# A change to a kernel

A Trainium2 kernel in Tile. Each change is traced through the code before it is run; then its result is given, and at the end why.

## The inputs

From the reference program:

~~~python
D_MODEL = 1024
BATCH = 1
SEQ = 512
DEPTH = 1
N_META = 16
BLOCK_Q = 128
DIFF_HEADS = 8
DIFF_HEAD_DIM = 64
DIFF_V_DIM = 2 * DIFF_HEAD_DIM
DIFF_QK = DIFF_HEADS * 2 * DIFF_HEAD_DIM
DIFF_WIDTH = DIFF_HEADS * DIFF_V_DIM
SB_HEADS = 16
SB_HEAD_DIM = 64
SB_WIDTH = SB_HEADS * SB_HEAD_DIM
IN_SIZES = [DIFF_QK, DIFF_QK, DIFF_WIDTH, DIFF_WIDTH,
            SB_WIDTH, SB_WIDTH, SB_WIDTH, SB_WIDTH,
            D_MODEL, D_MODEL]
IN_OFFSETS = [int(v) for v in np.cumsum(IN_SIZES)[:-1]]
N_IN = int(sum(IN_SIZES))
DN_ALPHA = (2.0 * DEPTH) ** 0.25
DN_BETA = (8.0 * DEPTH) ** -0.25
LN_EPS = 1e-5
RMS_EPS = 1e-5
kernel_name = 'hybrid_diffattn_stickbreaking_gated_merge'
_drawn_inputs = setup_inputs
def setup_inputs(seed: int = 0) -> dict:
    key = jax.random.key(seed)
    ks = jax.random.split(key, 14)
    f32 = jnp.float32
    x = jax.random.normal(ks[0], (BATCH, SEQ, D_MODEL), f32)
    meta_tokens = jax.random.normal(ks[1], (N_META, D_MODEL), f32)
    emb_ln_g = 1.0 + 0.02 * jax.random.normal(ks[2], (D_MODEL,), f32)
    emb_ln_b = 0.02 * jax.random.normal(ks[3], (D_MODEL,), f32)
    col_scale = np.concatenate([np.full((n,), DN_BETA if i in (2, 6) else 1.0, np.float32)
                                for i, n in enumerate(IN_SIZES)])
    w_in = jax.random.normal(ks[4], (DEPTH, D_MODEL, N_IN), f32) * (D_MODEL ** -0.5) * jnp.asarray(col_scale)
    b_gate = 0.01 * jax.random.normal(ks[5], (DEPTH, 2, D_MODEL), f32)
    diff_lambda = 0.1 * jax.random.normal(ks[6], (DEPTH, 4, DIFF_HEAD_DIM), f32)
    diff_subln_g = 1.0 + 0.02 * jax.random.normal(ks[7], (DEPTH, DIFF_V_DIM), f32)
    w_br_diff = jax.random.normal(ks[8], (DEPTH, DIFF_WIDTH, D_MODEL), f32) * (DIFF_WIDTH ** -0.5) * DN_BETA
    w_br_sb = jax.random.normal(ks[9], (DEPTH, SB_WIDTH, D_MODEL), f32) * (SB_WIDTH ** -0.5) * DN_BETA
    w_out = jax.random.normal(ks[10], (DEPTH, D_MODEL, D_MODEL), f32) * (D_MODEL ** -0.5) * DN_BETA
    ln_g = 1.0 + 0.02 * jax.random.normal(ks[11], (DEPTH, D_MODEL), f32)
    ln_b = 0.02 * jax.random.normal(ks[12], (DEPTH, D_MODEL), f32)
    return {'x': x, 'meta_tokens': meta_tokens, 'emb_ln_g': emb_ln_g, 'emb_ln_b': emb_ln_b,
            'w_in': w_in, 'b_gate': b_gate, 'diff_lambda': diff_lambda, 'diff_subln_g': diff_subln_g,
            'w_br_diff': w_br_diff, 'w_br_sb': w_br_sb, 'w_out': w_out, 'ln_g': ln_g, 'ln_b': ln_b}
def setup_inputs(seed=0):
    import zlib
    import numpy as np
    out = dict(_drawn_inputs(seed))
    spreads = {}
    factors = {'meta_tokens': 4.293,
     'emb_ln_g': 2.765,
     'emb_ln_b': 2.734,
     'b_gate': 34.679,
     'diff_lambda': 5.519,
     'diff_subln_g': 34.807,
     'ln_g': 7.984,
     'ln_b': 8.168}
    for name, (base, spread) in spreads.items():
        noise = np.random.default_rng([zlib.crc32(name.encode()), seed]).standard_normal(out[name].shape)
        drawn = base * np.exp(spread * noise) if base else spread * noise
        out[name] = __import__('jax').numpy.asarray(drawn.astype(out[name].dtype))
    for name, factor in factors.items():
        out[name] = (out[name] * factor).astype(out[name].dtype)
    return out
~~~

## The kernel

This version passes the check below. Parts that the changes do not touch are left out, as marked.

~~~python
from contextlib import ExitStack
import concourse.bass as bass
import concourse.tile as tile
from concourse import mybir
from concourse.bass import ds, ts
from concourse.masks import make_identity
from concourse._compat import with_exitstack
F32 = mybir.dt.float32
F32R = mybir.dt.float32r
BF16 = mybir.dt.bfloat16
AF = mybir.ActivationFunctionType
ALU = mybir.AluOpType
PSUM = bass.MemoryType.PSUM
P = 128
D = 1024
KT = D // P
S = 512
M = 16
L = M + S
NB = S // P
H2 = L // 2
EPS = 1e-5
LAM_INIT = 0.8 - 0.6
DN_ALPHA = 2.0 ** 0.25
NKEY = [M + P * (i + 1) for i in range(NB)]
AOFF = [0, 256, 640, 1152]
AW = 1792
ZOFF = [0, 144, 416, 816]
ZW = 1344
# ... lines 30 to 37 stand in the diff
def hybrid_block_kernel(ctx: ExitStack, tc: tile.TileContext, x, meta, emb_g, emb_b, w_in, b_gate,
                        diff_lambda, subln_g, w_br_d, w_br_s, w_out, ln_g, ln_b, out):
    nc = tc.nc
    v, s, g, pe = nc.vector, nc.scalar, nc.gpsimd, nc.tensor
    w_in = w_in[0].rearrange("(k p) n -> p k n", p=P)
    w_br_d = w_br_d[0].rearrange("(k p) n -> p k n", p=P)
    w_br_s = w_br_s[0].rearrange("(k p) n -> p k n", p=P)
    w_out = w_out[0].rearrange("(k p) n -> p k n", p=P)
    const = ctx.enter_context(tc.tile_pool(name="const", bufs=1))
    hpool = ctx.enter_context(tc.tile_pool(name="hT", bufs=1))
    wpool = ctx.enter_context(tc.tile_pool(name="w", bufs=3))
    ypool = ctx.enter_context(tc.tile_pool(name="y", bufs=1))
    gpool = ctx.enter_context(tc.tile_pool(name="g", bufs=6))
    dram = ctx.enter_context(tc.tile_pool(name="dram", bufs=1, space=bass.MemoryType.DRAM))
    early = ExitStack()
    apool = early.enter_context(tc.tile_pool(name="a", bufs=3))
    pj = ctx.enter_context(tc.tile_pool(name="pj", bufs=3, space=PSUM))
    psc = ctx.enter_context(tc.tile_pool(name="psc", bufs=2, space=PSUM))
    ptp = ctx.enter_context(tc.tile_pool(name="ptp", bufs=2, space=PSUM))
    pav = ctx.enter_context(tc.tile_pool(name="pav", bufs=1, space=PSUM))
    UNITS = [("d", h) for h in range(8)] + [("s", p) for p in range(8)]
    seq = [("qd", 0), ("qd", 1), ("kd", 0), ("vd", 0)]
    for u, (kind, n) in enumerate(UNITS):
        if u + 1 < len(UNITS):
            other, i = UNITS[u + 1]
# ... lines 63 to 70 stand in the diff
    items, names, loads = [], [], []
    for n, (kind, i) in enumerate(seq):
        if kind in ("BD", "BS", "wd", "ws"):
            if kind[0] == "B":
                tiles = [(w_br_d if kind == "BD" else w_br_s)[:, :, ts(2 * i + m, P)] for m in range(2)]
            else:
                tiles = [w_in[:, :, ds(COL[x + kind[1]] + i * P, P)] for x in "kv"]
            (a11, a12), (a21, a22) = [[w[:, ts(k, 4)] for k in range(2)] for w in tiles]
            ring = "rawa" if kind[0] == "B" else "rawk"
            o = len(loads)
            if ring == "rawa":
                loads += [(a11, None, "raw"), (a21, (a11,), ring), (a21, (a22,), ring), (a12, None, "raw"), (a22, None, "raw")]
                items += [o, o + 1, (o + 2, o), o + 3, o + 2, o + 4, (None, o + 3)]
            else:
                loads += [(a11, None, "raw"), (a21, (a11,), ring), (a21, (a22, a11), ring), (a12, None, "raw"),
                          (a21, (a22,), ring), (a22, None, "raw")]
                items += [o, o + 1, o + 2, o + 3, o + 4, o + 5, (o + 2, o + 3)]
        elif n < 4:
            items += [None, None]
        else:
            c = COL[kind] + i * P
            items += [len(loads), len(loads) + 1]
            loads += [(w_in[:, ts(k, 4), c:c + P], None, "raw") for k in range(2)]
        names += [(kind, i)] * (len(items) - len(names))
    for c in range(2):
        loads += [(w_out[:, k, ts(c, 512)], None, "raw") for k in range(KT)]
    WOUT = len(loads) - 2 * KT
    left = [0] * len(loads)
    for item in items:
        for l in item if isinstance(item, tuple) else [item]:
# ... lines 101 to 104 left out
    raw0 = ypool.tile([P, 4, KT, P], F32, tag="ys", name="raw0")
    raws, second, split, sums, later = {}, {}, [], {}, []
    rings = {"raw": (6, []), "rawk": (5, []), "rawa": (4, [])}
    sum_loads, other_loads = [[l for l, x in enumerate(loads) if (x[2] == "rawk") == y] for y in (True, False)]
    state = {"h": 0, "n": 0, "ahead": 4}
    pools = {"raw": wpool}
    def first_load(n):
        kind, i = seq[n]
        nc.sync.dma_start(raw0[:, n], w_in[:, :, ds(COL[kind] + i * P, P)])
    def fetch(most=99):
        for order in (sum_loads, other_loads):
            while order and most:
# ... lines 117 to 123 left out
                if more is not None:
# ... lines 125 to 127 left out
                    else:
                        for n in range(len(more)):
                            later.append((state["n"] + 3 + 3 * n, lambda l=l: added(l)))
                        later.sort(key=lambda x: x[0])
                raws[l] = raw
                log.append(order.pop(0))
                most -= 1
    def added(l):
        if second.get(l):
            placed(second[l].pop(0), ORDERED[3:])
# ... lines 138 to 148 left out
    def hi(h):
        assert len(split) == h
        item = items[h]
        assert not second.get(item)
        raw = raw0[:, h // 2, ts(h % 2, 4)] if item is None else sums.pop(h) if isinstance(item, tuple) else raws[item]
        wh, wl = [wpool.tile([P, 4, P], F32R, tag=w, name=w, bufs=6) for w in ("wh", "wl")]
        split.append((raw, wh, wl))
        s.copy(wh, raw)
# ... lines 157 to 171 left out
    def take(kind, i, count=2):
        h = state["h"]
        assert names[h:h + count] == [(kind, i)] * count, (names[h:h + count], kind, i)
# ... lines 175 to 185 left out
    def placed(work, engines=ORDERED):
        ins = nc.cur_bb.bb.instructions
        n = len(ins)
        work()
        for e in engines:
            new = next((i for i in ins[n:] if i.engine == e), None)
            old = next((ins[m] for m in range(n - 1, max(n - 400, 0), -1) if ins[m].engine == e), None)
            if new is not None and old is not None:
                follow(new, old)
    def keep_order(first, engines=ORDERED):
        before = {}
# ... lines 197 to 246 left out
    hTh = hpool.tile([P, KT, 48 + L], F32R, tag="hTh", name="hTh")[:, :, 48:]
    hTl = hpool.tile([P, KT, 48 + L], F32R, tag="hTl", name="hTl")[:, :, 48:]
# ... lines 249 to 269 left out
    def rstd(i, shift=False):
# ... lines 271 to 273 left out
        if shift:
            nmr[i] = rp.tile([P, 1], F32, tag="nmr", name="nmr")
            g.tensor_tensor(nmr[i], mv[:, 0:1], negone, op=ALU.mult)
            g.tensor_tensor(nmr[i], nmr[i], rs, op=ALU.mult)
    def norm_s(i, o):
        s.activation(xns[i][:, o], xts[i][:, o], AF.Identity, scale=xrs[:, i:i + 1], bias=nmr[i])
    def norm_v(i, o):
        v.tensor_scalar(xns[i][:, o], xts[i][:, o], xmv[:, i, 0:1], xrs[:, i:i + 1], op0=ALU.subtract, op1=ALU.mult)
# ... lines 282 to 284 left out
    A0 = [[apool.tile([P, S], F32R, tag=f"A{c}", name=f"A{c}") for c in range(2)] for n in range(2)]
# ... lines 286 to 289 left out
    def q_lo(n):
        for c, own, _ in reversed(HEADS):
            v.scalar_tensor_tensor(A0[n][c][HI], pss[n][own], 0.125, A0[n][0][own].bitcast(F32), op0=ALU.mult,
# ... lines 293 to 299 left out
    def pair_of(name, dtype=F32, n=L):
# ... lines 301 to 307 left out
    def scaled(b, k, eng=s):
# ... lines 309 to 311 left out
        else:
            v.tensor_scalar(o, i, cols[:, k:k + 1], cols[:, 8 + k:9 + k], op0=ALU.mult, op1=ALU.add)
    def query(n, o, w, k):
        pe.matmul(pss[n][:, ds(o, w)], raw0[:, n, k, :], hF[k][:, ds(M + o, w)], start=(k == 0), stop=(k == KT - 1))
    HALF = slice(M, M + 256), slice(M + 256, L)
    def high(half, k, copy):
        copy(hTh[:, k, HALF[half]], hF[k][:, HALF[half]])
# ... lines 319 to 328 left out
    def norm0():
        norm_v(0, X0)
        norm_s(0, X1)
        s.copy(cols[:, :16], av0[:, :16])
    def mnorm():
        v.tensor_scalar(mn, mt, mmv[:, 0:1], mrs, op0=ALU.subtract, op1=ALU.mult)
# ... lines 335 to 340 left out
    def meta():
        o = hM
        tmv = tm[:, :KT * M].rearrange("p (k m) -> p k m", k=KT)
        v.tensor_tensor(o, tmv, cols[:, 0:8].unsqueeze(2).to_broadcast([P, KT, M]), op=ALU.mult)
# ... lines 345 to 352 left out
    def lam0():
        for c in range(2):
            v.tensor_tensor_reduce(lscr, lamb[:, 2 * c, :], lamb[:, 2 * c + 1, :], 1.0, 0.0, ALU.mult, ALU.add,
# ... lines 356 to 360 left out
    steps = dict(a=scaled, d=lambda b, k: scaled(b, k, v), x=lambda b, k: query(0, P * b, P, k),
                 y=lambda h, k: query(1, 256 * h, 256, k), s=lambda h, k: high(h, k, s.copy),
                 h=lambda h, k: high(h, k, v.tensor_copy), l=low, N=norms, S=stat)
    steps["t"] = lambda i, j: turn(i, tps[i // 2], range(2 * j, 2 * j + 2))
    steps["F"] = fill
    steps["H"], steps["L"] = lambda n, c: hi(2 * n + c), lambda n, c: lo(2 * n + c)
    words = dict(lam0=lam0, lam1=lam1, lam2=lam2, hm=lambda: s.copy(hTh[:, :, :M], hM), lm=low_meta, norm0=norm0, mnorm=mnorm, mturn=mturn, meta=meta, more=more_banks,
                 m0=lambda: stats(4, 0), m1=lambda: stats(4, 1), mr=lambda: rstd(4))
    def order(text):
        for step in text.split():
            if step in words:
                words[step]()
            else:
                steps[step[0]](*map(int, step[1:]))
# ... lines 375 to 387 left out
    s.copy(cols[:, 16:33], tm[:, 128:145])
    s.mul(g08, cols[:, 32:33], 1.0 - LAM_INIT)
    start.close()
    def proj_tok(res, kind, i):
        n = take(kind, i)
        ps = pj.tile([P, 512], F32, tag="pj", name="ps")
        for k in range(KT):
            if k % 4 == 0:
                prep(n + k // 4 + state["ahead"])
            _, wh, wl = split[n + k // 4]
            pe.matmul(ps, wh[:, k % 4, :], hTh[:, k, M:], start=(k == 0), stop=False)
            pe.matmul(ps, wh[:, k % 4, :], hTl[:, k, M:], start=False, stop=False)
            pe.matmul(ps, wl[:, k % 4, :], hTh[:, k, M:], start=False, stop=(k == KT - 1))
            if k < KT - 1:
                yield 0.64
        res.append(ps)
    def proj_pos(res, kind, i):
        n = take(kind, i)
        for c in range(2):
            ps = pj.tile([P, 512], F32, tag="pj", name="ps")
            if n > 4:
                prep(n + c + state["ahead"])
            for k in range(KT):
                _, wh, wl = split[n + k // 4]
                for m, (a, b) in enumerate(((wh, hTh), (wh, hTl), (wl, hTh))):
                    pe.matmul(ps[:, :H2], a[:, k % 4, :], b[:, k, ts(c, H2)], start=(k == 0 and m == 0),
                              stop=(k == KT - 1 and m == 2))
                if k < KT - 1:
                    yield 0.33
            res.append(ps)
            if c == 0:
                yield 0.33
    def gate(n, j, y, store=None):
        res = []
        yield from proj_tok(res, "g" + n, j)
        sg = gpool.tile([P, S], F32, tag="sg", name="sg")
        s.activation(sg, res[0], AF.Sigmoid)
        v.tensor_tensor(sg, res[0], sg, op=ALU.mult)
        y = y()
        g.tensor_tensor(y, sg, y, op=ALU.mult)
# ... lines 428 to 433 stand in the diff
        yield from proj_tok(res, "m" + "ds"[c], j)
        if t is None:
            t = gpool.tile([P, S], F32, tag="sg", name=f"sm{c}")
        s.activation(t, res[0], AF.Sigmoid, bias=cols[:, 16 + 8 * c + j:17 + 8 * c + j])
        sm[c, j] = t
        yield 0.64
    def run(proj, steps=()):
        steps, now = sorted(steps, key=lambda x: x[0]), 0.0
        for part in proj:
            for dt in part:
                now += dt
                while steps and steps[0][0] <= now:
                    steps.pop(0)[1]()
        for _, step in steps:
            step()
    with tc.tile_pool(name="att", bufs=1) as ap:
        apads = []
        for n in range(2):
            a = ap.tile([P, AW], F32, name=f"apad{n}")
            for i in range(NB):
                g.memset(a[:, AOFF[i] + NKEY[i]:(AOFF + [AW])[i + 1]], 0.0)
            apads.append(a)
        tails = {}
        v4d = ap.tile([P, P], F32R, name="v4d")
        v4s = ap.tile([P, 4, 64], F32R, name="v4s")
        for n in ("d", 0, 1):
            tails[n] = (v4d if n == "d" else v4s[:, 2 * n:2 * n + 2].rearrange("p c d -> p (c d)"),
                        ap.tile([P, 32], F32R, name=f"a4{n}"))
        for t in (v4d, v4s, *(tails[n][1] for n in tails)):
            g.memset(t.bitcast(F32), 0.0)
        E = [ap.tile([P, ZW], F32, name=f"e{c}") for c in range(2)]
        diag, staged = [], []
        K = [ap.tile([P, 2, L], F32R, name=f"k{c}") for c in range(2)]
        for c in range(2):
            g.memset(K[c][HI, 1, :].bitcast(F32), 0.0)
        def stage_q(unit, kind, n):
            res = []
            yield from proj_tok(res, "q" + kind, n)
            ps = res[0]
            A = [apool.tile([P, S], F32R, tag=f"A{c}", name=f"A{c}") for c in range(2)]
            low = gpool.tile([P, S], F32R, tag="sg", name="low")
            s.activation(A[0], ps, AF.Copy, scale=0.125)
            v.scalar_tensor_tensor(low, ps, 0.125, A[0].bitcast(F32), op0=ALU.mult, op1=ALU.subtract)
            for o, src in ((A[1][LO], A[0][HI]), (A[1][HI], low[HI]), (A[0][HI], low[LO])):
                nc.sync.dma_start(o.bitcast(F32), src.bitcast(F32))
            unit["A"] = A
            yield 0.64
        def stage_k(unit, kind, n, direct=False):
            pss = []
            proj = proj_pos(pss, "k" + kind, n)
            for m in range(2):
                while len(pss) == m:
                    yield next(proj, 0.33)
                o, ps = ts(m, H2), pss[m][:, :H2]
                if direct:
                    s.copy(K[0][LO, 0, o], ps[LO])
                    v.tensor_tensor(K[0][LO, 1, o], ps[LO], K[0][LO, 0, o].bitcast(F32), op=ALU.subtract)
                    s.copy(K[0][HI, 0, o], ps[LO])
                    s.copy(K[1][HI, 0, o], ps[HI])
                    v.tensor_tensor(K[1][LO, 1, o], ps[HI], K[1][HI, 0, o].bitcast(F32), op=ALU.subtract)
                    s.copy(K[1][LO, 0, o], ps[HI])
                    continue
                t = ap.tile([P, 2, H2], F32R, tag="ks", name="ks", bufs=2)
                s.copy(t[:, 0], ps)
                v.tensor_tensor(t[:, 1], ps, t[:, 0].bitcast(F32), op=ALU.subtract)
                staged.append((o, t))
        def store_k():
            for o, t in staged:
                for c, own, _ in HEADS:
                    nc.sync.dma_start(K[c][LO, :, o].bitcast(F32), t[own].bitcast(F32))
                    nc.sync.dma_start(K[c][HI, 0, o].bitcast(F32), t[own, 0].bitcast(F32))
            staged.clear()
        def stage_v(unit, kind, n):
            pss = []
            proj = proj_pos(pss, "v" + kind, n)
            vT = ap.tile([P, L], F32, tag="vT", name="vT")
            for m in range(2):
                while len(pss) == m:
                    yield next(proj, 0.33)
                s.copy(vT[:, ts(m, H2)], pss[m][:, :H2])
            unit["vT"] = vT
        def input_sums(k):
            g.tensor_copy(hP[k][:, :, :M], hM[:, k:k + 5:4])
            b11, b12, b21, b22 = [hP[k][:, m, ts(n, H2)] for m in range(2) for n in range(2)]
            v.tensor_tensor(b22, b12, b22, op=ALU.subtract)
            v.tensor_tensor(b12, b11, b12, op=ALU.subtract)
            v.tensor_tensor(b11, b22, b11, op=ALU.subtract)
            v.tensor_tensor(b21, b11, b21, op=ALU.add)
            h, l = tS[0][:, k:k + 5:4], pair_of("tl", F32R)
            s.copy(h, hP[k])
            v.tensor_tensor(l, hP[k], h.bitcast(F32), op=ALU.subtract)
            tL.append(l)
        def stage_kv(unit, kind, n):
            i = take("w" + kind, n, 7)
            x, z, y = [pj.tile([P, 512], F32, tag="pj", name="q")[:, :H2] for m in range(3)]
# ... lines 529 to 535 stand in the diff
                prep(i + q + state["ahead"])
                _, wh, wl = split[i + q]
                bh, bl, m, half = of[b]
                for k in range(4):
                    h, l = bh[:, m + k, ts(half, H2)], bl[m + k][:, ts(half, H2)]
                    for j, (a, b) in enumerate(((wh, h), (wh, l), (wl, h))):
                        pe.matmul(bank, a[:, k, :], b, start=start and k == 0 and j == 0,
                                  stop=k == 3 and j == 2, skip_group_check=not start)
                    yield 0.36
            def keys(m, src):
                t = ap.tile([P, 2, H2], F32R, tag="ks", name="ks", bufs=2)
                s.copy(t[:, 0], src)
                v.tensor_tensor(t[:, 1], src, t[:, 0].bitcast(F32), op=ALU.subtract)
                staged.append((ts(m, H2), t))
            yield from product(0, x, 0)
            s.copy(u, x)
            yield from product(1, z, 5)
            s.copy(z7, z)
            yield from product(2, x, 4, False)
            s.copy(vT[:, :H2], x)
            yield from product(3, y, 1)
            v.tensor_tensor(u, y, u, op=ALU.add)
            keys(0, u)
            yield from product(4, x, 3, False)
            v.tensor_tensor(vT[:, H2:], z7, x, op=ALU.subtract)
            yield from product(5, z, 6, False)
            v.tensor_tensor(vT[:, :H2], z, vT[:, :H2], op=ALU.subtract)
            unit["vT"] = vT
            yield from product(6, x, 2, False)
            keys(1, x)
            store_k()
        def values(unit, kind):
            vT = unit["vT"]
            tv = ptp.tile([P, 512], F32, tag="tp", name="tv")
            for j in range(4):
                pe.transpose(tv[:, ts(j, P)], vT[:, ts(j, P)], ident)
# ... lines 572 to 574 left out
            pe.transpose(t4, vT[:, 512:528], ident)
            if kind == "d":
                V = V.rearrange("p (c j d) -> p c j d", c=2, j=4)
                V = [V[:, c] for c in range(2)]
                s.copy(V[0][:, :3, :], tvv[:, :3, :])
                v.tensor_tensor(V[1][:, :3, :], tvv[:, :3, :], V[0][:, :3, :].bitcast(F32), op=ALU.subtract)
                vf = ap.tile([P, P], F32, tag="vf", name="vf")
                s.copy(vf, tvv[:, 3, :])
                v4 = tails["d"][0]
                s.copy(v4[:M], t4)
                s.copy(v4[32:32 + M], t4)
                v.tensor_tensor(v4[64:64 + M], t4, v4[:M].bitcast(F32), op=ALU.subtract)
                unit["V"] = V, vf
            else:
                V = V.rearrange("p (j c d) -> p j c d", j=4, c=4)
                for h, l, src in ((V[:, :, 0:4:3], V[:, :, 1:3], tvv.rearrange("p j (c d) -> p j c d", c=2)),
                                  (v4s[:M, 0:4:3], v4s[:M, 1:3], t4.rearrange("p (c d) -> p c d", c=2))):
                    s.copy(h, src)
                    v.tensor_tensor(l, src, h.bitcast(F32), op=ALU.subtract)
                s.copy(v4s[32:32 + M, 0:4:3], t4.rearrange("p (c d) -> p c d", c=2))
                unit["V"] = [V[:, :, 2 * c:2 * c + 2].rearrange("p j c d -> p j (c d)") for c in range(2)]
        def logits(A, K, i):
            nk, q = NKEY[i], A[:, ts(i, P)]
            for k0, n in [(0, nk)] if nk <= 512 else [(0, H2), (H2, H2)]:
# ... lines 599 to 601 left out
                yield ps, k0, n
        def transposed(ta, a, head):
# ... lines 604 to 608 left out
            def split(t, w, n, o=0):
                h = ap.tile([P, w], F32R, tag=f"ah{n}", name=f"ah{n}")
                l = ap.tile([P, w], F32R, tag=f"al{n}", name=f"al{n}")
                s.copy(h, t[:, o:o + w])
                v.tensor_tensor(l, t[:, o:o + w], h.bitcast(F32), op=ALU.subtract)
                return h, l
            def part0():
                t0 = ptp.tile([P, 512], F32, tag="tp", name="t0")
                for i in range(4):
                    full(t0, i * P, i, 0)
                ta[0] = split(t0, 512, 0)
            def part1():
                t1 = ptp.tile([P, 512], F32, tag="tp", name="t1")
                strip(t1, 0, 0)
                strip(t1, 416, 3, rot=False)
                for i in range(1, 4):
                    full(t1, 32 + (i - 1) * P, i, 1)
                ta[1] = split(t1, 416, 1)
                a4, t4 = tails[head][1], t1[:M, 416:448]
                s.copy(a4[:M], t4)
                if head == "d":
                    s.copy(a4[64:64 + M], t4)
                v.tensor_tensor(a4[32:32 + M], t4, a4[:M].bitcast(F32), op=ALU.subtract)
            def part2():
# ... lines 633 to 638 left out
                ta[2] = split(t2, 288, 2)
                if head == "d":
                    ta[3] = ap.tile([P, 160], F32, tag="ah3", name="af3")
                    s.copy(ta[3], t2[:, 288:448])
                else:
                    ta[3] = split(t2, 160, 3, 288)
            return [part0, part1, part2]
        biases = []
        def d_scores(unit, h):
            A = unit["A"]
            bias = ap.tile([P, L], F32, tag="bias", name="bias", bufs=2)
            if h == 0:
                g.iota(bias, pattern=[[-1, L]], base=400, channel_multiplier=1, allow_small_or_imprecise_dtypes=True)
                g.affine_select(bias, bias, pattern=[[-1, L]], compare_op=ALU.is_ge, fill=1e30, base=400,
                                channel_multiplier=1)
            g.tensor_scalar(bias, biases[-1] if h else bias, 0.5 if h else -0.5, None, op0=ALU.mult)
            biases.append(bias)
            a = apads[h % 2]
            mn = ap.tile([P, NB, 2, 2], F32, tag="mn", name="mn", bufs=2)
            zs = ap.tile([P, NB, 2], F32, tag="zs", name="zs", bufs=2)
            rz = ap.tile([P, NB, 2], F32, tag="rz", name="rz", bufs=2)
            for i in reversed(range(NB)):
                nk = NKEY[i]
                e = [E[c][:, ZOFF[i]:ZOFF[i] + nk] for c in range(2)]
                for c in range(2):
                    m = mn[:, i, c, :]
                    for n, (ps, k0, use) in enumerate(logits(A[c], K[c], i)):
                        if n == 1:
                            yield
                        b0 = 384 - P * i + k0
                        v.tensor_tensor_reduce(e[c][:, k0:k0 + use], ps[:, :use], bias[:, b0:b0 + use], -1.0, 3e38,
                                               ALU.add, ALU.min, m[:, n:n + 1])
                    if nk > 512:
                        v.tensor_tensor(m[:, 0:1], m[:, 0:1], m[:, 1:2], op=ALU.min)
                    s.activation(e[c], e[c], AF.Exp, scale=-1.0, bias=m[:, 0:1], accum_out=zs[:, i, c:c + 1])
                    if c == 0:
                        yield
                r = rz[:, i, :]
                v.reciprocal(r, zs[:, i, :])
                v.tensor_scalar(r[:, 1:2], r[:, 1:2], nlam, None, op0=ALU.mult)
                v.tensor_scalar(e[0], e[0], r[:, 0:1], None, op0=ALU.mult)
                v.scalar_tensor_tensor(a[:, AOFF[i]:AOFF[i] + nk], e[1], r[:, 1:2], e[0], op0=ALU.mult, op1=ALU.add)
                yield
        def d_values(unit, ta):
            (vh, vl), vf = unit["V"]
            v4, a4 = tails["d"]
            av = pav.tile([P, 512], F32, tag="av", name="av")
            unit["av"] = av
            pe.matmul(av, vh[:, 0, :], ta[0][0], start=True, stop=False)
            pe.matmul(av[:, QOFF[3]:], vf, ta[3], start=False, stop=False)
            pe.matmul(av[:, QOFF[4]:], v4, a4, start=False, stop=False)
            for j in range(1, 3):
                o = av[:, QOFF[j]:]
                pe.matmul(o, vh[:, j, :], ta[j][0], start=False, stop=False)
                pe.matmul(o, vh[:, j, :], ta[j][1], start=False, stop=False)
                pe.matmul(o, vl[:, j, :], ta[j][0], start=False, stop=False)
            pe.matmul(av, vh[:, 0, :], ta[0][1], start=False, stop=False)
            pe.matmul(av, vl[:, 0, :], ta[0][0], start=False, stop=True)
            sq = ap.tile([P, S], F32, tag="sq", name="sq")
            s.activation(sq, av, AF.Square)
            sqh = gpool.tile([P, S], F32R, tag="sg", name="sqh")
            sql = gpool.tile([P, S], F32R, tag="sg", name="sql")
            s.copy(sqh, sq)
            g.tensor_tensor(sql, sq, sqh.bitcast(F32), op=ALU.subtract)
            unit["sq"] = sqh, sql
        def d_norm(unit, h):
            av, sq = unit["av"], unit["sq"]
            ms = ptp.tile([P, 512], F32, tag="tp", name="ms")
            pe.matmul(ms, onesm, sq[0], start=True, stop=False)
            pe.matmul(ms, onesm, sq[1], start=False, stop=True)
            r = ap.tile([P, S], F32, tag="sq", name="r")
# ... lines 710 to 716 left out
            y = gpool.tile([P, S], F32, tag="sg", name="yd")
            v.scalar_tensor_tensor(y, av, g08, r, op0=ALU.mult, op1=ALU.mult)
            nc.sync.dma_start(kept["d"][h], y)
        def s_scores(unit, c, first):
            A = unit["A"]
            a = apads[c]
            sg, om = E
            for i in reversed(range(NB)):
                nk, z0 = NKEY[i], ZOFF[i]
                for n, (ps, k0, use) in enumerate(logits(A[c], K[c], i)):
                    if n == 1:
                        yield
                    o = ds(z0 + k0, use)
                    s.activation(om[:, o], ps[:, :use], AF.Sigmoid, scale=-1.0)
                    behind("act", first)
                    s.activation(sg[:, o], ps[:, :use], AF.Sigmoid)
                    behind("act", first)
                rev = om[:, z0:z0 + nk][:, ::-1]
                v.tensor_tensor_scan(rev, rev, diag[0][:, L - nk:][:, ::-1], 0.0, ALU.mult, ALU.max)
                v.tensor_tensor(a[:, ds(AOFF[i], nk - 1)], sg[:, ds(z0, nk - 1)], om[:, ds(z0 + 1, nk - 1)],
                                op=ALU.mult)
                yield
        def s_values(unit, c, p, ta):
            V = unit["V"]
            v4, a4 = tails[c]
            own, oth = ((LO, HI), (HI, LO))[c]
            av = pav.tile([P, 512], F32, tag="av", name="av")
            pe.matmul(av, V[c][:, 0, :], ta[0][0], start=True, stop=False)
            pe.matmul(av[:, QOFF[4]:], v4, a4, start=False, stop=False)
            for j in range(1, 4):
                o = av[:, QOFF[j]:]
                pe.matmul(o, V[c][:, j, :], ta[j][0], start=False, stop=False)
                pe.matmul(o, V[c][:, j, :], ta[j][1], start=False, stop=False)
            pe.matmul(av, V[c][:, 0, :], ta[0][1], start=False, stop=True)
            half = ap.tile([P, S], F32, tag="sq", name="half")
            s.copy(half[own], av[oth])
            s.copy(unit["y"][own], av[own])
            placed(lambda: g.dma_start(unit["y"][own], half[own], accum_op=ALU.add), ORDERED[3:])
        def keys_values(unit, kind, n):
            if UNITS.index((kind, n)) >= SEVEN:
                return [stage_kv(unit, kind, n)]
            return [stage_k(unit, kind, n), stage_v(unit, kind, n)]
        def spread(gen, t0, dt, count):
# ... lines 760 to 766 stand in the diff
        for half in range(2):
            prep(8 + half)
        run([stage_v(units[0], *UNITS[0])])
        keep_order(first)
        pending = []
        for u, (kind, n) in enumerate(UNITS):
            unit = units[u]
            if u + 4 == SEVEN:
                pools["rawk"] = ap
            last = u + 1 == len(UNITS)
            proj = [] if last else keys_values(units[u + 1], *UNITS[u + 1])
            if u + 2 < len(UNITS):
                proj.append(stage_q(units[u + 2], *UNITS[u + 2]))
            steps = pending + [(0.6, lambda unit=unit: values(unit, kind))]
# ... lines 781 to 797 stand in the diff
                    diag.append(ap.tile([P, L], F32, tag="bias", name="diag", bufs=2))
                    g.memset(diag[0], 0.0)
                    g.tensor_copy(diag[0][:, L - P:], ident)
                    for a in apads:
                        for i in range(NB):
                            g.memset(a[:, ds(AOFF[i] + NKEY[i] - 1, 1)], 0.0)
                if last:
                    ydT = [pair_of("ydT", n=S) for k in range(4)]
                    ydT = [ydT[k % 4][:, k // 4, :] for k in range(8)]
                    ysT = ypool.tile([P, 8, S], F32, tag="ys", name="ysT")
                    ysT = [ysT[:, k, :] for k in range(8)]
                    unit["y"] = ysT[7]
                    def fill_in(y, of):
                        placed(lambda: nc.sync.dma_start(y, of), [mybir.EngineType.SP])
                    fill_in(ydT[7], kept["d"][7])
                    for m, (y, of) in enumerate(((ydT, "gd"), (ysT, "gs"))):
                        for j in range(7):
                            steps.append((1.3 + 1.5 * (7 * m + j), lambda o=y[j], x=kept[of][j]: fill_in(o, x)))
# ... lines 816 to 825 stand in the diff
                    parts = transposed(ta, apads[c], c)
                    steps += [(7.0 + 6.5 * c + 0.7 * m, f) for m, f in enumerate(parts)]
                    steps.append((10.5 + 6.5 * c, lambda c=c, ta=ta: s_values(unit, c, n, ta)))
            run(proj, steps)
    early.close()
    first = len(nc.cur_bb.bb.instructions)
    lp = ctx.enter_context(tc.tile_pool(name="late", bufs=1))
    lr = ctx.enter_context(tc.tile_pool(name="later", bufs=2))
    pools["rawa"] = lp
    LEFT, RIGHT = ts(0, 256), ts(1, 256)
    def operands(y):
        gh, gl = [lp.tile([P, 7, 4, 256], F32R, tag=n, name=n) for n in ("gh", "gl")]
        def part(i):
            a, b = y[i], y[i + 4]
            t = lp.tile([P, 4, 256], F32, tag="tmp", name="t", bufs=2)
            v.tensor_tensor(t[:, 0, :], a[:, LEFT], a[:, RIGHT], op=ALU.subtract)
            v.tensor_tensor(t[:, 2, :], a[:, RIGHT], b[:, RIGHT], op=ALU.subtract)
            v.tensor_tensor(t[:, 1, :], t[:, 2, :], a[:, LEFT], op=ALU.subtract)
            v.tensor_tensor(t[:, 3, :], t[:, 1, :], b[:, LEFT], op=ALU.add)
            for o, src in ((slice(0, 1), a[:, LEFT].unsqueeze(1)), (slice(1, 3), b.rearrange("p (a n) -> p a n", a=2)),
                           (slice(3, 7), t)):
                s.copy(gh[:, o, i, :], src)
                v.tensor_tensor(gl[:, o, i, :], src, gh[:, o, i, :].bitcast(F32), op=ALU.subtract)
        return (gh, gl), [lambda i=i: part(i) for i in range(4)]
    def pair(kind, p, G, t, done):
        h = take(kind, p, 7)
        gh, gl = G
        of = [(pj, "pj")] * 3 if p % 2 == 0 else [(psc, "sc"), (psc, "sc"), (ptp, "tp")]
        x, z, y = [pool.tile([P, 512], F32, tag=tag, name="q")[:, :256] for pool, tag in of]
        tmp = lp.tile([P, 4, 256], F32, tag="tmp", name="t", bufs=2)
        u, z7, w = c11, c22, c21 = [tmp[:, n, :] for n in range(3)]
        def product(q, bank, n, start=True):
            prep(h + q + state["ahead"])
            _, wh, wl = split[h + q]
            for k in range(4):
                for m, (a, b) in enumerate(((wh, gh), (wh, gl), (wl, gh))):
                    pe.matmul(bank, a[:, k, :], b[:, n, k, :], start=start and k == 0 and m == 0, stop=k == 3 and m == 2,
                              skip_group_check=not start)
                yield 0.35
        yield from product(0, x, 0)
        s.copy(u, x)
        yield from product(1, z, 5)
        s.copy(z7, z)
        yield from product(2, x, 4, False)
        s.copy(w, x)
        yield from product(3, y, 1)
        v.tensor_tensor(c11, y, u, op=ALU.add)
        yield from product(4, x, 3, False)
        v.tensor_tensor(c22, z7, x, op=ALU.subtract)
        v.tensor_tensor(t[0][:, LEFT], t[0][:, LEFT], c11, op=ALU.mult)
        v.tensor_tensor(t[1][:, RIGHT], t[1][:, RIGHT], c22, op=ALU.mult)
        yield from product(5, z, 6, False)
        v.tensor_tensor(c21, z, w, op=ALU.subtract)
        v.tensor_tensor(t[1][:, LEFT], t[1][:, LEFT], c21, op=ALU.mult)
        done(1)
        yield from product(6, x, 2, False)
        v.tensor_tensor(t[0][:, RIGHT], x, t[0][:, RIGHT], op=ALU.mult)
        done(0)
    MD = [sm[0, j] if j < 3 else lp.tile([P, S], F32, tag="td", name="td", bufs=5) for j in range(8)]
    G, parts = operands(ydT)
    early_ms = [gpool.tile([P, S], F32, tag="sg", name="sm1") for j in range(2)]
    run([merge_gate(0, j, MD[j]) for j in range(3, 8)] + [merge_gate(1, j, early_ms[j]) for j in range(2)],
        [(3.5 + 7.5 * i, f) for i, f in enumerate(parts)])
    for p in range(4):
        run([pair("BD", p, G, MD[2 * p:2 * p + 2], lambda m: None)])
    ss = [pair_of("ss", n=S) for j in range(3)]
    MS = early_ms + [t[:, j, :] for t in ss for j in range(2)]
    G, parts = operands(ysT)
    run([merge_gate(1, j, MS[j]) for j in range(2, 7)], [(0.3 + 5.5 * i, f) for i, f in enumerate(parts)])
    MH = [None] * KT
    ML = ypool.tile([P, KT, S], F32R, tag="ys", name="ml")
    def rounded(j):
        pool, tag, bufs = (gpool, "sg", 6) if j < 3 else (lp, "td", 5)
        MH[j] = pool.tile([P, S], F32R, tag=tag, name="mh", bufs=bufs)
        s.copy(MH[j], MS[j])
    def rest(j):
        v.tensor_tensor(ML[:, j, :], MS[j], MH[j].bitcast(F32), op=ALU.subtract)
    def merged(j):
# ... lines 904 to 908 left out
        later.append((state["n"] + wait, lambda: rounded(j)))
        later.append((state["n"] + wait + 1, lambda: rest(j)))
        later.sort(key=lambda x: x[0])
    def split_out(c, k):
        l = WOUT + c * KT + k
        raw = raws[l].rearrange("p a b -> p (a b)")
        s.copy(WO[c][0][:, k, :], raw)
# ... lines 916 to 921 left out
    for p in range(4):
        steps = []
        if p == 3:
            run([merge_gate(1, 7, MS[7])], [(4.4, further)])
            WO = [[hpool.tile([P, KT, 512], F32R, tag=f"hT{x}", name=f"wo0{x}") for x in "hl"]]
            steps = [(0.8 + 1.6 * k, lambda k=k: split_out(0, k)) for k in range(5)]
        run([pair("BS", p, G, MS[2 * p:2 * p + 2], lambda m, p=p: merged(2 * p + m))], steps)
# ... lines 929 to 939 left out
    def residual(t, c):
        hr = hrs[t][c]
        v.scalar_tensor_tensor(hr, hr, xmv[:, t, 0:1], vec["eg", c], op0=ALU.subtract, op1=ALU.mult)
        v.scalar_tensor_tensor(hr, hr, xrs[:, t:t + 1], vec["eb", c], op0=ALU.mult, op1=ALU.add)
# ... lines 944 to 950 left out
    WO.append([lp.tile([P, KT, 512], F32R, tag=f"g{x}", name=f"wo1{x}") for x in "hl"])
# ... lines 952 to 959 left out
    for c in range(2):
        for t in range(NB):
            st, final = sts[t], t == NB - 1
            for o, w in [(0, 256), (256, 256)] if final and c else [(0, 512)]:
# ... lines 964 to 968 left out
                for n, (k, (m, w)) in enumerate(products):
                    pe.matmul(ps, MH[k][:, ts(t, P)] if m == "h" else ML[:, k, ts(t, P)], WO[c]["hl".index(w)][:, k, r],
                              start=(n == 0), stop=(n == 3 * KT - 1))
                if o == 0:
                    for work in MEANWHILE[NB * c + t]:
                        work()
# ... lines 975 to 977 left out
                v.scalar_tensor_tensor(hr[:, r], hr[:, r], DN_ALPHA, ps, op0=ALU.mult, op1=ALU.add)
# ... lines 979 to 987 left out
            def shift(c, o, w):
                a = hrs[t][c][:, ds(o, w)]
                v.scalar_tensor_tensor(a, a, mv[:, 0:1], lgb[0][:, ds(512 * c + o, w)], op0=ALU.subtract, op1=ALU.mult)
            def scale(c, o, w):
                a = hrs[t][c][:, ds(o, w)]
                v.scalar_tensor_tensor(a, a, rs, lgb[1][:, ds(512 * c + o, w)], op0=ALU.mult, op1=ALU.add)
# ... lines 994 to 1008 left out
def kernel(**inputs):
# ... lines 1010 to 1012 left out
    from concourse import mybir as _mybir
    from concourse.bass_utils import run_bass_kernel_spmd as _run
    nc = _bacc.Bacc("TRN2", target_bir_lowering=False, num_devices=1)
    arrays, args = {}, []
    for name in _INS:
        a = _np.ascontiguousarray(inputs[name])
        arrays[f"in_{name}_dram"] = a
        args.append(nc.dram_tensor(f"in_{name}_dram", a.shape, _mybir.dt.from_np(a.dtype), kind="ExternalInput").ap())
    for i, (shape, dtype) in enumerate(_OUTS):
        dt = _mybir.dt.from_np(_np.dtype(dtype))
        args.append(nc.dram_tensor(f"out_{i}_dram", shape, dt, kind="ExternalOutput").ap())
# ... lines 1024 to 1028 left out
~~~

## The check

Each version is built for the chip and then run in the instruction-level simulator with its race detector on. The run must end, and the outputs must be finite and agree with the reference within bounds. A version can fail by a data race, a semaphore race, a deadlock, NaN or inf, wrong values, a read of memory that it has not written, or a refusal by the build. The simulator fills memory that was never written with NaN and refuses most reads of bytes that still belong to an earlier tile. Tile gives a tile its slot at its first write; tiles of one tag take their slots in the order in which the code first writes them, while other ready work may be reordered; a deadlock over slots is found when the kernel is built.

## Change 1, to the kernel above

~~~diff
--- before.py
+++ after.py
@@ -30,8 +30,9 @@
 COL = dict(qd=0, kd=1024, vd=2048, gd=3072, qs=4096, ks=5120, vs=6144, gs=7168, md=8192, ms=9216)
 ORDERED = [mybir.EngineType.PE, mybir.EngineType.DVE, mybir.EngineType.Activation, mybir.EngineType.Pool]
 WARM = 14
-SEVEN = 8
-TD = (0.85, 11.0, 14.5)
+SEVEN = 5
+TD = [(0.85, 11.0, 14.5), (0.95, 13.0, 16.5)]
+GATE_AT = {4: 0, 5: 1, 6: 2, 7: 3, 8: 4, 10: 5, 12: 6}
 QOFF = [0, 96, 224, 352, 480]
 LO, HI = slice(0, 64), slice(64, 128)
 @with_exitstack
@@ -63,8 +64,10 @@
             seq += [(x + other, i) for x in ("w" if u + 1 >= SEVEN else "kv")]
             if u + 2 < len(UNITS):
                 seq.append(("q" + UNITS[u + 2][0], UNITS[u + 2][1]))
+            if u in GATE_AT:
+                seq.append(("gd", GATE_AT[u]))
             if kind == "s":
-                seq += [("gd", n), ("gs", n)]
+                seq.append(("gs", n))
     seq += [("gd", 7), ("md", 0), ("md", 1), ("md", 2), ("gs", 7)]
     seq += [("md", j) for j in range(3, 8)] + [("ms", 0), ("ms", 1)] + [("BD", p) for p in range(4)]
     seq += [("ms", j) for j in range(2, 7)] + [("BS", p) for p in range(3)] + [("ms", 7), ("BS", 3)]
@@ -428,6 +431,26 @@
         if store is not None:
             nc.sync.dma_start(store, y)
         yield 0.64
+    def raw_gate(j, store):
+        res = []
+        yield from proj_tok(res, "gd", j)
+        t = gpool.tile([P, S], F32, tag="sg", name="gr")
+        s.copy(t, res[0])
+        nc.sync.dma_start(store, t)
+        yield 0.64
+    def late_gate(y, projected, store):
+        t = []
+        def load():
+            t.extend(gpool.tile([P, S], F32, tag="sg", name=x) for x in ("gr", "yd"))
+            nc.sync.dma_start(t[0], projected)
+            nc.sync.dma_start(t[1], y)
+        def work():
+            sg = gpool.tile([P, S], F32, tag="sg", name="sg")
+            s.activation(sg, t[0], AF.Sigmoid)
+            v.tensor_tensor(t[0], t[0], sg, op=ALU.mult)
+            g.tensor_tensor(t[1], t[0], t[1], op=ALU.mult)
+            nc.sync.dma_start(store, t[1])
+        return load, work
     sm = {}
     def merge_gate(c, j, t=None):
         res = []
@@ -529,7 +552,7 @@
             if not kvt:
                 kvt.append(pair_of("kvt"))
             u, z7 = kvt[0][:, 0, :H2], kvt[0][:, 0, H2:]
-            vT = kvt[0][:, 1, :] if UNITS.index((kind, n)) % 2 == 0 else ap.tile([P, L], F32, tag="vT", name="vT")
+            vT = kvt[0][:, 1, :] if (UNITS.index((kind, n)) - SEVEN) % 2 == 0 else ap.tile([P, L], F32, tag="vT", name="vT")
             of = [(hTh, [hTl[:, k] for k in range(KT)], m, n) for m, n in ((0, 0), (4, 0), (4, 1))]
             of += [(tS[0], [tL[k % 4][:, k // 4] for k in range(KT)], m, n) for m, n in ((0, 1), (0, 0), (4, 1), (4, 0))]
             def product(q, bank, b, start=True):
@@ -760,7 +783,7 @@
             return [(t0 + dt * m, lambda: next(gen)) for m in range(count)]
         units = [{} for _ in UNITS]
         tS, tL, kvt = [], [], []
-        kept = {x: [dram.tile([P, S], F32, name=f"{x}{j}") for j in range(8)] for x in ("d", "gd", "gs")}
+        kept = {x: [dram.tile([P, S], F32, name=f"{x}{j}") for j in range(8)] for x in ("d", "r", "gd", "gs")}
         for n in range(2):
             units[n]["A"] = A0[n]
         run([stage_k(units[0], *UNITS[0], True)], [(2.7, then)])
@@ -781,17 +804,19 @@
             pending = []
             if u + 1 < SEVEN:
                 steps.append((9.2, store_k))
-            if u + 4 in (SEVEN + 1, SEVEN + 2):
+            if u in range(SEVEN - 5, SEVEN - 1):
                 if not tS:
                     tS.append(ypool.tile([P, KT, L], F32R, tag="ys", name="tS"))
-                for m in range(2):
-                    steps.append((5.0 + 6.0 * m, lambda k=2 * (u + 3 - SEVEN) + m: placed(lambda: input_sums(k))))
+                steps.append((8.0, lambda k=u + 5 - SEVEN: placed(lambda: input_sums(k))))
+            if u in GATE_AT:
+                proj.append(raw_gate(GATE_AT[u], kept["r"][GATE_AT[u]]))
             if kind == "d":
                 ta = {}
-                steps += spread(d_scores(unit, n), 0.0, TD[0], 10)
+                dt, t0, t1 = TD[u in GATE_AT]
+                steps += spread(d_scores(unit, n), 0.0, dt, 10)
                 parts = transposed(ta, apads[n % 2], "d")
-                steps += [(TD[1] + 0.7 * m, f) for m, f in enumerate(parts)]
-                steps.append((TD[2], lambda: d_values(unit, ta)))
+                steps += [(t0 + 0.7 * m, f) for m, f in enumerate(parts)]
+                steps.append((t1, lambda: d_values(unit, ta)))
                 pending = [(3.0 if n < 7 else 5.8, lambda unit=unit, n=n: d_norm(unit, n))]
             else:
                 if n == 0:
@@ -816,10 +841,9 @@
                     proj += [gate("d", n, lambda: ydT[7]), merge_gate(0, 0), merge_gate(0, 1), merge_gate(0, 2),
                              gate("s", n, lambda: ysT[7])]
                 else:
-                    yd, unit["y"] = [gpool.tile([P, S], F32, tag="sg", name=x) for x in ("yd", "ys")]
-                    nc.sync.dma_start(yd, kept["d"][n])
-                    proj += [gate("d", n, lambda yd=yd: yd, kept["gd"][n]),
-                             gate("s", n, lambda unit=unit: unit["y"], kept["gs"][n])]
+                    unit["y"] = gpool.tile([P, S], F32, tag="sg", name="ys")
+                    steps += zip((12.0, 20.0), late_gate(*(kept[x][n] for x in ("d", "r", "gd"))))
+                    proj.append(gate("s", n, lambda unit=unit: unit["y"], kept["gs"][n]))
                 for c in range(2):
                     ta = {}
                     steps += spread(s_scores(unit, c, n == 0), (2.0 + 4.3 * c) if n == 0 else 4.4 * c, 0.85, 5)
~~~

### Trace

1. Hunks in order.
- `SEVEN` goes 8→5. `TD` becomes two triples. `GATE_AT` maps runs 4,5,6,7,8,10,12 to gates 0..6.
- `seq`: `("gd", GATE_AT[u])` is added after the q entry. An s unit now adds only `("gs", n)`.
- New `raw_gate` (gpool "sg", DRAM store) and `late_gate` (three "sg" tiles; load and work split).
- `stage_kv`: parity of `vT` is counted from `SEVEN`.
- `kept` gains eight DRAM tiles "r".
- Loop: one `input_sums` per run in runs 0..3 at 8.0. `raw_gate` joins `proj`. d timings come from `TD[u in GATE_AT]`.
- s branch: `yd` and gate "d" leave `proj`; `late_gate` steps come at 12.0 and 20.0; only gate "s" remains in `proj`.

2. Does each `take` meet its name in `seq`? Run 4: seq is wd5, qd6, gd0; proj is `stage_kv`, `stage_q`, `raw_gate(0)`. Run 8: ws1 (unit 9), qs2 (unit 10), gd4, gs0; proj has the same order. Run 9: w, q, gs. Run 14: w, then gs6, no q because 16 < 16 is false. Run 15: gd7, md0..2, gs7. All agree, and gates 0..6 each occur once.

3. Input sums: `k=u + 5 - SEVEN` with SEVEN=5 gives 0,1,2,3 in runs 0..3. `stage_kv` first runs in run 4, when `tL` holds four entries. `tS` takes the "ys" slot of `raw0`. The readers of `raw0` are halves 0..7, and the last of these feed `stage_v(units[0])` before the loop. The sums overwrite `hP` in place; the printed readers of `hF` (`query`, `high`) are in the opening section. This closes on the printed lines; the body of `pair_of` is left out.

4. Is `kvt` safe with the new parity? Units 5,7,...,15 use `kvt[0][:, 1, :]`, and 6,8,...,14 use the `ap` tile "vT". Unit 4 uses the `ap` tile through `stage_v`, so neighbours alternate. Unit 15's vT is read by `values` at 0.6 of run 15. `fill_in(ydT[7], ...)` stands before that read, but it needs only the slot of a finished pair such as a `tl`. `kvt` itself is a different tile and stays held until its read. No printed line contradicts this.

5. Can `store_k` inside `stage_kv` overwrite K before the current unit has read it? `product` yields 4 × 0.36, seven times, 10.08 in all, and `store_k` follows. d scores in runs 4..7: ten steps at 0.95, last at 8.55. s scores: 4.4 + 4 × 0.85 = 7.8; for n = 0, 6.3 + 3.4 = 9.7. All precede 10.08. In runs 0..3 `store_k` at 9.2 follows scores ending at 7.65. Closed.

6. `rawk` ring: `pools["rawk"] = ap` at u = 1, three runs before the first use, as 4 was before 7. Runs 1..3 have 6 halves each, the same count as old runs 4..6. Later runs have 9 to 13 halves; the old minimum was 9. The lines of `fetch` that decide the rest are left out.

7. DRAM order for `late_gate`: r0..r3 are written in runs 4..7 and read in 8..11. r4 is written in 8 and read in 12, r5 in 10 and read in 13, r6 in 12 and read in 14. d0..d6 are stored by `d_norm` in runs 1..7. `kept["gd"][j]` is stored at the latest in run 14 and filled in run 15. Every read follows its write.

8. "sg" slots, six. In an s run the ys tile, the two late tiles, one gate `sg`, and one more (`low`, the raw gr or the late sg) are live in program order: five at most. In run 8 `sqh` and `sql` end at `d_norm` (5.8), before ys is written at 10.5. No cycle.
PSUM: `stage_kv` holds three "pj" banks, and the projections after it begin once it ends. Operands of the new Pool instruction are fp32 in SBUF; it touches no PSUM, which the Trainium skill's PSUM page forbids to GpSimd.

9. Now gate "s" and its operand. `gate` calls `yield from proj_tok`, then `y = y()` and `g.tensor_tensor(y, sg, y, op=ALU.mult)`, then the store. The operand `unit["y"]` is written only by `s_values`: `s.copy(unit["y"][own], av[own])` plus the accumulate DMA on `own`. For c = 0 that is LO at 10.5; for c = 1 it is HI at `10.5 + 6.5 * c` = 17.0. So the multiply must be traced after 17.0.
- Run 8: 10.08 + q 5.12 + raw 5.12 + 4.48 = 24.8. Good.
- Run 9, also 11 and 13: 10.08 + 5.12 + 7 × 0.64 = 19.68. Good.
- Runs 10 and 12 are like run 8.
- Run 14 (n = 6): `u + 2 < len(UNITS)` is 16 < 16, so no `stage_q`; 14 is not in `GATE_AT`, so no `raw_gate`. proj is `stage_kv`, gate "s". The multiply comes at 10.08 + 4.48 = 14.56.

10. Can the step still come first? `run` fires a step only when `steps[0][0] <= now`. At 14.56 the steps up to 14.56 have fired, among them `s_values` c = 0 (10.5) and parts 0 and 1 of c = 1 (13.5, 14.2). Part 2 is at 14.9 and `s_values` c = 1 at 17.0; the latter comes only in the closing `for _, step in steps`, after all of proj. Before the change run 14 also had gate "d": 10.08 + 5.12 + 4.48 = 19.68, past 17.0. The removed projection was what delayed this one.

11. Consequence: the multiply reads all 128 partitions of the run 14 ys tile while partitions 64..127 were never written for that tile. Its slot was given at the LO write at 10.5 and belonged to earlier "sg" tiles, so the HI bytes belong to an earlier tile. Tile derives dependencies from traced order, so no later write of HI can be put before this read. `s_values` c = 1 then becomes a write after the read, and `kept["gs"][6]` would also have been stored too early.

12. Run 15: gd7 takes 5.12, three merge gates 15.36, then gs7 reaches its multiply at 24.96, after 17.0. Only run 14 is affected.

13. Weighing: names, sums, DRAM order, K stores and slots close on printed lines. The run 14 read of the unwritten upper half of ys is certain on every schedule, since it is fixed in traced order. The simulator refuses such a read before any output comparison. Wrong values would be only the later symptom.

Verdict before the run: it reads memory that it has not written, or goes out of bounds (chance of passing: 4 in 100).

### Result

The version read memory that it had not written, or went out of bounds.

~~~text
RuntimeError: Attempt to read data for sbuf tensor ys_6241 (id: 886) accessed memory that's potentially conflicting with
  - low_6164 (line 497, id: 874)
~~~

## Trying a fix

Steps 9 to 11 found this fault: `ys_6241` is the run 14 `ys` tile, read at 14.56 before HI is written at 17.0. `low_6164`, at line 497, fits the "sg" tile that `stage_q` wrote in run 13. Run 14's second `s_values` must precede the multiply.

~~~diff
--- before.py
+++ after.py
@@ -849,6 +849,7 @@
                     steps += spread(s_scores(unit, c, n == 0), (2.0 + 4.3 * c) if n == 0 else 4.4 * c, 0.85, 5)
                     parts = transposed(ta, apads[c], c)
-                    steps += [(7.0 + 6.5 * c + 0.7 * m, f) for m, f in enumerate(parts)]
-                    steps.append((10.5 + 6.5 * c, lambda c=c, ta=ta: s_values(unit, c, n, ta)))
+                    lag = (3.8 if n == 6 else 6.5) * c
+                    steps += [(7.0 + lag + 0.7 * m, f) for m, f in enumerate(parts)]
+                    steps.append((10.5 + lag, lambda c=c, ta=ta: s_values(unit, c, n, ta)))
             run(proj, steps)
     early.close()
~~~

For n = 6 the second head's parts now come at 10.8, 11.5 and 12.2 and its `s_values` at 14.3, so HI is written before the multiply at 14.56. The parts still follow the scores, which end at 7.8, and the first head's `s_values` at 10.5, so the shared `ah` and `al` slots turn over in order. The margin of 0.26 is small but fixed in traced order. The main risk is a fault in run 15 or later that this read hid. Chance of passing: 86 in 100.

The patched version passed the check.

The run confirms that bringing run 14's second `s_values` forward to 14.3 ends the refused read; a hidden fault did not show, and the patched version was not run on a chip. The patch cures the fault and keeps the whole change. It gives up run 14's wider gap between the two heads and leaves a margin of 0.26 in step times. Another place to mend is the multiply, which could be delayed past 17.0.

## Why change 1 failed

The deciding rules are that Tile keeps conflicting accesses to a tile in the order in which the code traces them, and that the simulator refuses most reads of bytes that still belong to an earlier tile (the check). Step times set that traced order, so a reader of the whole tile has to come after the writer of each half. Before the change, the "d" gate in `proj` gave run 14 this order by its length alone.

A chip would be harmed (not run): `kept["gs"][6]` would be stored with an upper half made from stale bytes, and head c = 1's result would come after the store.

The trace in hindsight. The trace's verdict was right. Steps 9 and 10 decided it, and step 11 gave the consequence. The counts recomputed there hold: 24.8, 19.68 and 14.56, and 24.96 in step 12.

Step 3 is false in "The readers of `raw0` are halves 0..7": `query` reads `raw0[:, n, k, :]` for n = 0 and 1 as the matmul's first operand, and only halves 4..7 are split from it. The omission does not touch the finding.

Step 4's "needs only the slot of a finished pair such as a `tl`" is a guess, since `pair_of` is left out. Steps 3 and 6 also lean on left-out lines, of `pair_of` and `fetch`, so step 13's claim that the sums and the slots close on printed lines is too strong. The failing version was built and ran as far as the read, so its slots made no deadlock. The patched version keeps the input sums, the `vT` parity and `SEVEN = 5`, and it passed.

To carry over. When a change adds, removes or moves work in a time-driven schedule, recompute for every run, the last ones without `stage_q` included, whether each reader of a tile is still traced after the steps that write the parts it reads.
